# A change to a kernel

A Trainium2 kernel in Tile. Each change is traced through the code before it is run; then its result is given, and at the end why.

## The inputs

From the reference program:

~~~python
D_MODEL = 1024
BATCH = 1
SEQ = 256
DEPTH = 1
POOL_WINDOWS = (2, 4, 8, 16)
POOL_GROUPS = 4
POOL_GC = 64
POOL_W = POOL_GROUPS * POOL_GC
M_HEADS = 4
M_DH = 64
M_W = M_HEADS * M_DH
M_CONV = 4
M_CHUNK = 128
A_HEADS = 8
A_DH = 64
A_W = A_HEADS * A_DH
MOBA_BLOCK = 256
MOBA_TOPK = 3
Q_BLOCK = 128
MIX_W = POOL_W + M_W + A_W
OFF_MQK = POOL_W
OFF_MV = OFF_MQK + 2 * M_W
OFF_MO = OFF_MV + M_W
OFF_MI = OFF_MO + M_W
OFF_MF = OFF_MI + M_HEADS
OFF_A = OFF_MF + M_HEADS
IN_W = OFF_A + 3 * A_W
D_FF = 2816
FFN_CONV = 3
EPS = 1e-6
kernel_name = 'hybrid_pool_mlstm_moba_convffn'
_drawn_inputs = setup_inputs
def setup_inputs(seed: int = 0) -> dict:
    key = jax.random.key(seed)
    ks = jax.random.split(key, 18)
    nrm = jax.random.normal
    f32 = jnp.float32
    return {
        'x': nrm(ks[0], (BATCH, SEQ, D_MODEL), f32),
        'ln1_g': 1.0 + 0.02 * nrm(ks[1], (DEPTH, D_MODEL), f32),
        'w_in': nrm(ks[2], (DEPTH, D_MODEL, IN_W), f32) * D_MODEL ** -0.5,
        'pool_w': nrm(ks[3], (DEPTH, POOL_GROUPS, POOL_GC, POOL_GC), f32) * POOL_GC ** -0.5,
        'pool_scale': 1.0 + 0.1 * nrm(ks[4], (DEPTH, POOL_W), f32),
        'm_conv': nrm(ks[5], (DEPTH, M_CONV, 2 * M_W), f32) * M_CONV ** -0.5,
        'm_b_i': 0.1 * nrm(ks[6], (DEPTH, M_HEADS), f32),
        'm_b_f': jnp.linspace(3.0, 6.0, M_HEADS, dtype=f32)[None, :] + 0.01 * nrm(ks[7], (DEPTH, M_HEADS), f32),
        'm_norm_g': 1.0 + 0.02 * nrm(ks[8], (DEPTH, M_W), f32),
        'a_q_g': 1.0 + 0.02 * nrm(ks[9], (DEPTH, A_DH), f32),
        'a_k_g': 1.0 + 0.02 * nrm(ks[10], (DEPTH, A_DH), f32),
        'w_out': nrm(ks[11], (DEPTH, MIX_W, D_MODEL), f32) * MIX_W ** -0.5,
        'ln2_g': 1.0 + 0.02 * nrm(ks[12], (DEPTH, D_MODEL), f32),
        'w_up': nrm(ks[13], (DEPTH, D_MODEL, 2 * D_FF), f32) * D_MODEL ** -0.5,
        'ffn_conv': nrm(ks[14], (DEPTH, FFN_CONV, 2 * D_FF), f32) * FFN_CONV ** -0.5,
        'w_down': nrm(ks[15], (DEPTH, D_FF, D_MODEL), f32) * D_FF ** -0.5,
    }
def setup_inputs(seed=0):
    import zlib
    import numpy as np
    out = dict(_drawn_inputs(seed))
    spreads = {}
    factors = {'ln1_g': 3.854,
     'm_b_i': 195.212,
     'm_norm_g': 29.081,
     'a_q_g': 8.0,
     'a_k_g': 8.0,
     'ln2_g': 4.284}
    for name, (base, spread) in spreads.items():
        noise = np.random.default_rng([zlib.crc32(name.encode()), seed]).standard_normal(out[name].shape)
        drawn = base * np.exp(spread * noise) if base else spread * noise
        out[name] = __import__('jax').numpy.asarray(drawn.astype(out[name].dtype))
    for name, factor in factors.items():
        out[name] = (out[name] * factor).astype(out[name].dtype)
    return out
~~~

## The kernel

This version passes the check below. Parts that the changes do not touch are left out, as marked.

~~~python
from contextlib import ExitStack
import numpy as np
import concourse.bass as bass
import concourse.tile as tile
from concourse import mybir
from concourse._compat import with_exitstack
F32 = mybir.dt.float32
F32R = mybir.dt.float32r
BF16 = mybir.dt.bfloat16
AF = mybir.ActivationFunctionType
ALU = mybir.AluOpType
AX = mybir.AxisListType
P = 128
S = 256
D = 1024
KT = D // P
NT = S // P
# ... lines 18 to 21 left out
WIN = (2, 4, 8, 16)
# ... lines 23 to 35 left out
PLACE = {
# ... lines 37 to 41 left out
    7): 3.064854, ("sa", 1): 3.1, ("of", 0, 5): 3.25, ("of", 1, 5): 3.3, ("hi", 1, 0): 3.4, ("of", 0, 6): 3.45,
    ("lo", 1, 0): 3.5, ("hi", 1, 1): 3.55, ("lo", 1, 1): 3.6, ("of", 1, 6): 3.65, ("of", 0, 7): 3.7, ("of", 1,
    7): 3.75, ("sa", 2): 3.8, ("sa", 3): 3.85, ("hi", 1, 2): 3.9, ("lo", 1, 2): 3.92, ("h", 3): 3.934091, ("l",
    3): 3.95, ("hi", 1, 3): 4.667, "n1s": 5.06357, "sum": 5.16357, "setup": 5.29657, ("hi", 2, 0): 5.465431,
    "ld": 5.510634, ("lo", 1, 3): 5.56357, "n1g": 6.375886, "n1n": 6.376586, ("lo", 2, 0): 6.442435, ("hi", 2,
    1): 6.443135, ("of", 1): 6.502359, ("vi", 0): 6.667, ("lo", 2, 1): 6.702359, ("hi", 3, 0): 7.751561, ("vi",
    1): 7.8, ("lo", 3, 0): 9.2, ("of", 0): 9.4, "pg": 9.6, "ga": 9.8, "gain": 10.2, "gm": 10.4, "rbt":
    10.465689, "rb": 10.466389, "gs": 10.6, "bm": 10.8, ("hi", 3, 1): 11.2, ("lo", 3, 1): 11.4, ("hi", 4, 0):
    12.6, "br": 12.641628, ("hi", 5, 0): 12.657334, "gc": 12.8, ("hi", 4, 1): 12.891099, ("hi", 5, 1):
    12.891799, ("cz", "mq", 0): 13.25, ("lo", 4, 0): 13.5, ("cz", "mq", 1): 13.667496, "gco": 13.75, ("lo", 5,
    0): 14.5, ("cy", "mq", 0): 16.22563, ("hi", 6, 1): 16.431567, ("cy", "mq", 1): 16.681567, ("hi", 6, 0):
    16.900324, "gce": 17.336131, ("lo", 4, 1): 17.536131, ("ct", "mq", 0): 18.923608, ("lo", 6, 1): 19.123608,
    ("ct", "mq", 1): 19.333, ("lo", 5, 1): 19.356876, ("hi", 7, 0): 19.573608, ("cz", "mk", 0): 19.756439,
    ("hi", 7, 1): 19.974283, ("lo", 6, 0): 20.129047, ("cz", "mk", 1): 20.129747, ("cy", "mk", 0): 20.210096,
    ("cy", "mk", 1): 20.553096, ("ct", "mk", 0): 21.286, ("ct", "mk", 1): 21.429, "sig": 21.571, ("hi", 8, 0):
    21.695816, ("lo", 7, 0): 21.696516, ("si", ("mk", 0)): 21.76009, ("si", ("mq", 0)): 21.857, ("hq", "akA",
    0): 22.557677, ("si", ("mk", 1)): 22.558377, ("si", ("mq", 1)): 22.649106, ("lo", 7, 1): 22.667, ("gg", 1):
    23.363106, "bs": 23.429, ("wt", 3): 23.571, ("wt", 2): 23.714, ("gg", 0): 24.714, ("hq", "aqA", 1):
    24.820418, ("hq", "akA", 1): 24.857, ("plz", 0): 25.071, ("mS", 0): 25.143, ("wt", 0): 25.280511, ("hq",
    "aqA", 0): 25.281211, ("hs", "akA", 0): 25.319364, ("qe", "aqA", 0): 25.338098, ("mS", 1): 25.357, ("hs",
    "akA", 1): 25.429, ("hm", "akA"): 25.5, ("hg", "akA"): 25.571, ("qe", "aqA", 1): 25.740981, ("me", 2):
    25.786, ("me", 0): 25.801288, ("kn", "A"): 25.857, ("ke", "A", 0): 25.929, ("ke", "A", 1): 26.2, ("wt", 1):
    26.4, ("me", 3): 26.539857, ("me", 1): 26.6, ("hi", 10, 0): 26.8, ("plz", 1): 27.671124, ("kT", "A"):
    28.077, ("hi", 8, 1): 28.231, ("ko", "A", 0): 28.308, ("hs", "aqA", 0): 28.385, ("qT", "A"): 28.462, ("hs",
    "aqA", 1): 28.538, ("mN", 0): 28.615, ("qo", "A", 1): 28.692, ("hm", "aqA"): 28.769, ("ko", "A", 1): 28.846,
    ("md", 0): 28.923, ("hg", "aqA"): 29.1, ("lo", 8, 0): 29.2, ("qo", "A", 0): 29.3, ("S", "A", 0): 29.430955,
# ... lines 68 to 101 stand in the diff
PAIRS = {"A": ("akA", "aqA"), "B": ("akB", "aqB"), "V": ("avA", "avB")}
OUT_K = [0, 2, 4, 6]
N_IN = len(IN_UNITS)
N_OUT = len(OUT_K)
N_DOWN = D_FF // 256
U_OUT = N_IN
U_UP = U_OUT + N_OUT
# ... lines 109 to 115 stand in the diff
Q_MC = Q_G2 + KT
Q_PS = Q_MC + 16
Q_GQ = Q_PS + 2
Q_GK = Q_GQ + 1
Q_BI = Q_GK + 1
Q_BF = Q_BI + 1
Q_FC = Q_BF + 1
Q_END = Q_FC + 3 * 2 * NPAIR
@with_exitstack
def kernel_body(
    ctx: ExitStack,
    tc: tile.TileContext,
# ... lines 128 to 134 left out
):
    nc = tc.nc
    cpool = ctx.enter_context(tc.tile_pool(name="cpool", bufs=1))
    wpool = ctx.enter_context(tc.tile_pool(name="wpool", bufs=3))
    first_half = ExitStack()
    tpool = first_half.enter_context(tc.tile_pool(name="tpool", bufs=2))
    dpool = ctx.enter_context(tc.tile_pool(name="dpool", bufs=1, space=bass.MemoryType.DRAM))
    psum = ctx.enter_context(tc.tile_pool(name="psum", bufs=4, space=bass.MemoryType.PSUM))
    mix = ExitStack()
    psum_m = mix.enter_context(tc.tile_pool(name="psum_m", bufs=4, space=bass.MemoryType.PSUM))
    mpool = first_half.enter_context(tc.tile_pool(name="mpool", bufs=1))
    ctx.enter_context(tc.manual_schedule())
# ... lines 147 to 153 stand in the diff
        return psum.tile(shape, F32, tag="aux", name=name, bufs=4)
    hi_t, lo_t, raw_t, home = {}, {}, {}, {}
    more_raw = []
    def unit_cols(u):
        return UMAX if u < N_IN and IN_UNITS[u] in ("vi", "of") else 2048
    s_far, s_raw = {}, {}
    later = [(U_DOWN + i, x) for i in range(N_DOWN) for x in range(1 + (i in SEVEN))]
    def load(u, at=None):
        x = 0
        if u >= U_DOWN:
            if not later:
                return
            u, x = later.pop(0)
        n = 2048 if x else 3 * 512 if u - U_DOWN in SEVEN else unit_cols(u)
        raw = at
        if at is None:
            raw = wpool.tile([P, UMAX], F32, tag="raw", name=f"{('raw', 'sum')[x]}{u}", bufs=RAW_BUFS)
        home[u, x] = at
# ... lines 172 to 180 left out
    def split_hi(u, part, parts):
        if u not in hi_t:
            hi_t[u] = wpool.tile([P, SLOT], F32R, tag="hi", name=f"hi{u}", bufs=HL_BUFS)
        n = unit_cols(u)
        s = slice(part * n // parts, (part + 1) * n // parts)
        nc.scalar.activation(hi_t[u][:, s], raw_t[u][:, s], AF.Copy)
    def split_lo(u, part, parts):
        if u not in lo_t:
            lo_t[u] = wpool.tile([P, SLOT], F32R, tag="lo", name=f"lo{u}", bufs=HL_BUFS)
        n = unit_cols(u)
        s = slice(part * n // parts, (part + 1) * n // parts)
# ... lines 192 to 200 left out
    ones = mpool.tile([P, P], F32, name="ones")
    par = cpool.tile([P, Q_END], F32, name="par")
    con = mpool.tile([P, C_END], F32, name="con")
    nc.gpsimd.memset(ones, 1.0)
    nc.gpsimd.affine_select(ident, ones, [[-1, P]], ALU.is_equal, 0.0, base=0, channel_multiplier=1)
    head = [wpool.tile([P, UMAX], F32, tag="raw", name=f"head{q}", bufs=RAW_BUFS) for q in range(2)]
# ... lines 207 to 211 left out
        return blocks[k // 4][:, k % 4, S:]
    raw_t[1] = wpool.tile([P, UMAX], F32, tag="raw", name="raw1", bufs=RAW_BUFS)
    def first_load(p):
        a, b = PARTS[p]
        c = slice(KT * (a > 0) + HB * a, KT + HB * b)
        d = slice(KT * (0 < a < 4) + HB * (a % 4), KT * (a < 4) + HB * (a % 4 + b - a))
        nc.sync.dma_start(head[a // 4][:, d], xt[:, c])
    for p in range(len(PARTS)):
        first_load(p)
    for a in (0, 4):
        c = slice(a * UMAX // KT, (a + 4) * UMAX // KT)
        nc.sync.dma_start(raw_t[1][:, c], wg[:, c])
# ... lines 224 to 230 stand in the diff
    def table(name):
        nc.scalar.preload_act_table_set(name)
    def hi_lo(hi, lo, src):
        nc.scalar.activation(hi, src, AF.Copy)
        nc.vector.tensor_sub(lo, src, hi.bitcast(F32))
    def rsqrt(v, shape, tag):
        r = tpool.tile(shape, F32, tag=f"{tag}r0", name=f"{tag}r0")
        t = tpool.tile(shape, F32, tag=f"{tag}nt", name=f"{tag}nt")
        nc.scalar.activation(t, v, AF.Ln)
        nc.scalar.activation(r, t, AF.Exp, scale=-0.5)
        nc.vector.scalar_tensor_tensor(t, r, -0.5, r, op0=ALU.mult, op1=ALU.mult)
        nc.vector.tensor_mul(t, t, v)
# ... lines 243 to 247 left out
    def norm_square(t, c, parts, tag):
        if c == 0:
            sst[t] = tpool.tile([P, parts], F32, tag=f"ss{parts}", name=f"{tag}ss{t}")
# ... lines 251 to 253 left out
    def norm_sum(t, tag):
        ss = sst[t]
        v = tpool.tile([P, 1], F32, tag="ssv", name=f"{tag}v{t}")
# ... lines 257 to 260 left out
    def norm_apply(t, tag):
        r = rsqrt(sst[t], [P, 1], "row")
        xn = big(f"{tag}xn{t}")
        for c in range(2):
            s = slice(c * 512, c * 512 + 512)
# ... lines 266 to 272 left out
    def norm_transpose(t, tag):
        if t:
            up_t["r", t] = aux([P, 512], f"upr{t}")
        pts = [aux([P, 3, P], f"{tag}pt{t}_{b}") for b in range(3)]
# ... lines 277 to 279 left out
    def norm_evict(t, pts, g, ks=range(KT)):
        for k in [NORM_ORDER[i] for i in ks]:
            dh = h_hi[:, k, t * P:(t + 1) * P]
            dl = h_lo[:, k, t * P:(t + 1) * P]
            pt = pts[k // 3][:, k % 3, :]
            nc.scalar.activation(dh, pt, AF.Copy, scale=g[:, k:k + 1])
            nc.vector.scalar_tensor_tensor(dl, pt, g[:, k:k + 1], dh.bitcast(F32), op0=ALU.mult, op1=ALU.subtract)
# ... lines 287 to 296 left out
    def product_rows(u, dst, t, ks=range(KT)):
        hw, lw = operand(hi_t, u), operand(lo_t, u)
        ts_ = slice(t * P, (t + 1) * P)
        for two in zip(ks[::2], ks[1::2]):
            for k in two:
                nc.tensor.matmul(dst, h_hi[:, k, ts_], hw[:, k, :], start=k == 0, stop=False)
                nc.tensor.matmul(dst, h_lo[:, k, ts_], hw[:, k, :], start=False, stop=False)
            for k in two:
# ... lines 305 to 313 left out
    h_fb = wpool.tile([P, SLOT], F32, tag="hi", name="h_f", bufs=HL_BUFS)
    h_f = h_fb[:, :KT * S].rearrange("p (k c) -> p k c", c=S)
    sq1 = wpool.tile([P, SLOT], F32, tag="lo", name="sq1", bufs=HL_BUFS)[:, :KT * S]
    sqk = sq1.rearrange("p (k c) -> p k c", c=S)
    rb = mpool.tile([P, S], F32, name="rb")
# ... lines 319 to 321 left out
    def first_hi(q):
        ks = slice(*QUARTERS[q])
        nc.scalar.activation(h_hi[:, ks, :], h_f[:, ks, :], AF.Copy)
    def first_lo(q):
        ks = slice(*QUARTERS[q])
# ... lines 327 to 332 left out
    n1v = tpool.tile([P, NT], F32, tag="n1v", name="n1v")
    def first_square(q):
        ks = slice(*QUARTERS[q])
# ... lines 336 to 346 left out
    def first_factors():
        r = newton("n1")
        for t in range(NT):
            r_t[t] = r[:, t:t + 1]
            diag = mid(f"diag{t}", P)
# ... lines 352 to 358 left out
    def factors():
        nc.scalar.activation(rb, r_t["b"], AF.Copy)
    pieces = {}
    def put(key, f, *after, at=None):
        place = PLACE.get(key, at)
        if place is None:
            place = max(pieces[a][0] for a in after) + STEP
        for a in after:
            assert pieces[a][0] < place, (key, a)
        pieces[key] = (place, f, after)
    mix_hi = mpool.tile([P, KT, S], F32R, name="mix_hi")
    mix_lo = mpool.tile([P, KT, S], F32R, name="mix_lo")
    mask = mpool.tile([P, S], F32, name="mask")
    mb = mpool.tile([P, 3, 4, P], F32, name="mb")
    gg = mpool.tile([P, 1], F32, name="gg")
    v_aug = mpool.tile([P, NT, 4, 65], F32, name="v_aug")
    gates = mpool.tile([P, NT, 8], F32, name="gates")
    gm = mpool.tile([P, NT, 256], F32, name="gm")
    rows = mpool.tile([4, 2, S], F32, name="rows")
    cols = mpool.tile([P, NT, 8], F32, name="cols")
    av = mpool.tile([P, NT, 512], F32, name="av")
    ps_t, sb = {}, {}
# ... lines 381 to 392 left out
    def bulk_pair(name, t, half):
# ... lines 394 to 399 left out
        dst, ts_ = ps_t[name[0], t], slice(t * P, (t + 1) * P)
# ... lines 401 to 415 left out
            nc.tensor.matmul(ps_t["of", t], h_f[:, k, t * P:(t + 1) * P], wk(k), start=k == 0, stop=k == KT - 1)
    def evict_of(t):
        ps = ps_t["of", t]
        nc.scalar.activation(gates[:, t, 4:8], ps[:, 256:260], AF.Copy, scale=r_t[t])
        nc.scalar.activation(gm[:, t, :], ps[:, :256], AF.Copy, scale=r_t[t])
    def evict_vi(t):
        ps = ps_t["vi", t]
        nc.scalar.activation(gates[:, t, 0:4], ps[:, 256:260], AF.Copy, scale=r_t[t])
        nc.scalar.activation(v_aug[:, t, :, :64], ps[:, :256].rearrange("p (h e) -> p h e", e=64), AF.Copy,
                             scale=r_t[t])
    def conv_z(name, j):
        z = tpool.tile([P, S], F32, tag="cz", name=f"{name}z{j}")
        nc.vector.tensor_mul(z, ps_t[name, j], rb)
        sb["z", name, j] = z
    def conv_y(name, j):
        y = mpool.tile([P, S], F32, name=f"{name}T{j}")
        nc.scalar.activation(y, sb["z", name, j], AF.Copy, scale=pcol(Q_MC + (0 if name == "mq" else 2) + j + 12))
        sb[name, j] = y
# ... lines 434 to 441 left out
    def sigmoids():
# ... lines 443 to 445 left out
        for key in QK:
            sb["sg", key] = mid("sg")
# ... lines 448 to 451 left out
    def gate_gain(t):
        nc.vector.tensor_mul(gm[:, t, :], gm[:, t, :], con[:, C_MN:C_MN + 256])
    def guess(key, v, shape, tag):
# ... lines 455 to 457 left out
        nc.scalar.activation(r, t, AF.Exp, scale=-0.5)
# ... lines 459 to 465 left out
    def head_squares(name, t):
        sq = mid(f"{name}sq{t}")
        nc.scalar.activation(sq, ps_t[name, t], AF.Square, scale=r_t[t])
        sb["sq", name, t] = sq
    def head_sums(name, t):
        if t == 0:
            sb["ss", name] = tpool.tile([P, NT, 4], F32, tag=name[:2] + "ss", name=f"{name}ss")
# ... lines 473 to 479 left out
    def evict_q(name, t):
        q = mid(f"{name}{t}")
        nc.scalar.activation(q, ps_t[name, t], AF.Copy, scale=r_t[t])
# ... lines 483 to 490 left out
    def evict_k(g, t):
        k = mid(f"kn{g}{t}")
# ... lines 493 to 496 left out
    def qk_t(name):
        pt = aux([P, 2, S], f"{name}T")
        for j in range(2):
            for t in range(NT):
                nc.tensor.transpose(pt[:, j, t * P:(t + 1) * P], sb["row", name, t][:, j * P:(j + 1) * P], ident)
        ps_t["T", name] = pt
    def qk_out(name, j):
        y = mpool.tile([P, S], F32, name=f"{name}T{j}")
        nc.scalar.activation(y, ps_t["T", name][:, j, :], AF.Copy, scale=gg if name[1] == "k" else 1.0)
        sb[name, j] = y
    def evict_av(name, t):
        c = 256 * (name == "avB")
        nc.scalar.activation(av[:, t, c:c + 256], ps_t[name, t], AF.Copy, scale=r_t[t])
# ... lines 510 to 517 left out
    def gate_logs():
        fa = mid("fa")[:4, :]
        nc.scalar.activation(fa, ps_t["pg"][:, 1, :], AF.Abs, bias=b_f)
        nc.scalar.activation(fa, fa, AF.Exp, scale=-1.0)
        nc.scalar.activation(fa, fa, AF.Ln, bias=1.0)
        sb["fa"] = fa
    def gate_min():
        sb["mn"] = mid("mn")[:4, :]
        nc.vector.tensor_scalar(sb["mn"], ps_t["pg"][:, 1, :], b_f, 0.0, op0=ALU.add, op1=ALU.min)
    def gate_scans():
        mr = mid("mr", 384)[:4, :]
        nc.vector.tensor_tensor_scan(gc, sb["mn"], sb["fa"], 0.0, op0=ALU.add, op1=ALU.subtract)
        nc.vector.scalar_tensor_tensor(ar, ps_t["pg"][:, 0, :], b_i, gc, op0=ALU.add, op1=ALU.subtract)
        nc.vector.tensor_tensor_scan(mr[:, P:], ar, ar, 0.0, op0=ALU.max, op1=ALU.max)
        nc.vector.tensor_copy(mr[:, :P], mr[:, S:])
        nc.vector.tensor_add(gc, gc, mr[:, P:])
        sb["mr"] = mr
    def spread_max():
        sb["far"] = dpool.tile([3, 4, P], F32, name="far")
        nc.sync.dma_start(sb["far"].rearrange("b h c -> h b c"), sb["mr"].rearrange("h (b c) -> h b c", c=P))
# ... lines 538 to 550 left out
    def gate_cols_exp():
        nc.scalar.activation(cols[:, :, 4:8], ps_t["mcols"][:, :, 4:8], AF.Exp, scale=-1.0)
    def decay(h):
        e = mb[:, :, h, :]
        nc.scalar.activation(e[:, 1:], e[:, 1:], AF.Exp, bias=cols[:, 0, h:h + 1], scale=-1.0)
        nc.scalar.activation(e[:, 0], e[:, 0], AF.Exp, bias=cols[:, 1, h:h + 1], scale=-1.0)
        sb["wt", h] = e
    def mscore_t(j):
# ... lines 559 to 561 left out
        for s, o in ((0, slice(1, 3)), (1, 0)):
            for half in range(2):
                hs = slice(64 * half, 64 * half + 64)
                nc.tensor.matmul(ps_t["mS", 2 * j + half][:, o], k[hs, s * P:(s + 1) * P], q[hs, s * P:],
# ... lines 566 to 579 left out
    def mnum(t):
        pn = ps_t["num", t]
        num, den = pn[:, :, :64], pn[:, :, 64]
        rho = tpool.tile([P, 4], F32, tag="rho", name=f"rho{t}")
# ... lines 584 to 586 left out
        hm = mid(f"hm{t}").rearrange("p (h e) -> p h e", e=64)
        nc.vector.tensor_tensor(hm, num, rho.unsqueeze(2).to_broadcast([P, 4, 64]), op=ALU.mult)
        sb["hm", t] = hm
    def mnum_squares(t):
        sq = mid(f"hsq{t}").rearrange("p (h e) -> p h e", e=64)
        nc.scalar.activation(sq, sb["hm", t], AF.Square)
        sb["hsq", t] = sq
    def mnum_sums(t):
        v = tpool.tile([P, 4], F32, tag="hv", name=f"hv{t}")
# ... lines 596 to 598 left out
    def mnum_guess(t):
        guess(("hm", t), sb["hv", t], [P, 4], "hm")
    def mnorm(t):
        hm, r = sb["hm", t], newton(("hm", t))
        nc.vector.tensor_tensor(hm, hm, r.unsqueeze(2).to_broadcast([P, 4, 64]), op=ALU.mult)
        hf = hm.rearrange("p h e -> p (h e)")
        nc.vector.tensor_mul(hf, hf, gm[:, t, :])
        sb["hf", t] = hf
    def mout_t(t):
        pt = aux([P, 2, P], f"hmT{t}")
        for j in range(2):
            nc.tensor.transpose(pt[:, j, :], sb["hf", t][:, j * P:(j + 1) * P], ident)
        ps_t["hmT", t] = pt
    def out_hi(dst, key):
        nc.scalar.activation(mix_hi[dst], ps_t[key], AF.Copy)
    def out_lo(dst, key):
        nc.vector.tensor_sub(mix_lo[dst], ps_t[key], mix_hi[dst].bitcast(F32))
    spans = ((0, slice(0, P)), (1, slice(P, 384)))
    def score_t(g, j):
        q, k = sb["aq" + g, j], sb["ak" + g, j]
        pss = [aux([P, 384], f"S{g}{j}{half}") for half in range(2)]
        for o, t in ((slice(0, P), slice(0, P)), (slice(P, 384), slice(P, S))):
            for half in range(2):
                hs = slice(64 * half, 64 * half + 64)
                nc.tensor.matmul(pss[half][:, o], q[hs, t], k[hs, :t.stop], start=True, stop=True)
        ps_t["S", g, j] = pss
    def prob_max(g, j):
        pss, rq = ps_t["S", g, j], sb["rq", g]
        mx = tpool.tile([P, 2, NT], F32, tag="mx", name=f"mx{g}{j}")
        pr = big(f"pr{g}{j}")[:, :768].rearrange("p (h c) -> p h c", c=384)
        sb["pr", g, j] = pr
        for half in range(2):
            for t, s in spans:
                nc.vector.tensor_tensor_reduce(pr[:, half, s], pss[half][:, s], mask[:, P - P * t:], 1.0, 3 * NEG,
                                               op0=ALU.add, op1=ALU.max, accum_out=mx[:, half, t:t + 1])
        for half in range(2):
            nc.vector.scalar_tensor_tensor(mx[:, half, :], mx[:, half, :], -1.0, rq[:, :, 2 * j + half],
                                           op0=ALU.mult, op1=ALU.mult)
        sb["mx", g, j] = mx
    def prob_exp(g, j):
        pr, rq, mx = sb["pr", g, j], sb["rq", g], sb["mx", g, j]
        sm = tpool.tile([P, 2, NT], F32, tag="sm", name=f"sm{g}{j}")
        for half in range(2):
            for t, s in spans:
                nc.scalar.activation(pr[:, half, s], pr[:, half, s], AF.Exp, bias=mx[:, half, t:t + 1],
                                     scale=rq[:, t, 2 * j + half:2 * j + half + 1],
# ... lines 645 to 651 left out
    def prob_div_act(g, j):
        pr, sm = sb["pr", g, j]
        for t, s in spans:
            nc.scalar.activation(pr[:, 0, s], pr[:, 0, s], AF.Copy, scale=sm[:, 0, t:t + 1])
    def probs_t(g, j, half):
        pr = sb["pr", g, j][0]
        pt = aux([P, 384], f"PT{g}{j}{half}")
        for c in range(0, 384, P):
            nc.tensor.transpose(pt[:, c:c + P], pr[:, half, c:c + P], ident)
        ps_t["PT", g, j, half] = pt
    def probs_sb(g, j, half):
        p = mid(f"pts{g}{j}{half}", 384)
        if half:
            nc.vector.tensor_copy(p, ps_t["PT", g, j, half])
        else:
            nc.scalar.activation(p, ps_t["PT", g, j, half], AF.Copy)
        sb["PT", g, j, half] = p
    def attn_t(g, j):
        tix = 2 * (g == "B") + j
        po = aux([P, S], f"O{g}{j}")
        for s in range(2):
            for half in range(2):
                hd = slice((2 * tix + half) * 64, (2 * tix + half) * 64 + 64)
                o, pts = po[64 * half:64 * half + 64, :], sb["PT", g, j, half]
                if s == 0:
                    nc.tensor.matmul(o, av[:, 0, hd], pts[:, :S], start=True, stop=False)
                else:
# ... lines 679 to 700 stand in the diff
        nc.tensor.matmul(py, con[:, C_PW + j * P:C_PW + (j + 1) * P], sb["pld", j], start=True, stop=True)
        ps_t["ply", j] = py
    def pool_hi(j):
        nc.scalar.activation(mix_hi[:, j, :], ps_t["ply", j], AF.Copy, scale=pcol(Q_PS + j))
    def pool_lo(j):
        nc.vector.scalar_tensor_tensor(mix_lo[:, j, :], ps_t["ply", j], pcol(Q_PS + j),
                                       mix_hi[:, j, :].bitcast(F32), op0=ALU.mult, op1=ALU.subtract)
    acc = {}
    def rows_product(u, lhs, kk, first, last, t, cs=(0, 1), ks=(0, 1), sub=(0, 512)):
        hw = hi_t[u][:, :2048].rearrange("p (k c) -> p k c", c=D)
        lw = lo_t[u][:, :2048].rearrange("p (k c) -> p k c", c=D)
        tok = slice(t * P, (t + 1) * P)
# ... lines 713 to 724 left out
    def residual(t, c):
        s = slice(c * 512, c * 512 + 512)
        nc.vector.tensor_add(xs[:, t, s], acc[t, c], xs[:, t, s])
    def do(f, *a):
        return lambda: f(*a)
    NP = len(PARTS)
    for p in range(NP):
        put(("f", p), do(first_full, p), at=2 * p - 11)
        for t in range(NT):
            put(("of", t, p), do(of_rows, t, p), ("f", p), *([("of", t, p - 1)] if p else []),
                *([("of", 0, p)] if t else [("of", 1, p - 1)] if p else []), at=2 * p - 9.5 + 0.2 * t)
    for q in range(4):
        f = [("f", p) for p in range(*QUARTERS[q])]
        put(("h", q), do(first_hi, q), *f, at=2 * q - 8.5)
        put(("l", q), do(first_lo, q), ("h", q), at=2 * q - 8)
    for q in range(4):
        put(("hi", 1, q), do(split_hi, 1, q, 4), at=(-0.5, 0, 4.4, 4.5)[q])
        put(("lo", 1, q), do(split_lo, 1, q, 4), ("hi", 1, q), at=(0.5, 1, 4.45, 4.55)[q])
    for q in range(4):
        put(("sq", q), do(first_square, q), at=2 * q - 8.45)
    put("ld", next_loads, ("of", 1, NP - 1), *((n, q) for n in ("h", "l", "sq") for q in range(4)), at=0.5)
    for n in range(4):
        put(("sa", n), do(first_add, n),
            *((("sq", 2 * n), ("sq", 2 * n + 1)) if n < 2 else (("sa", 0), ("sa", 1)) if n == 2 else (("sa", 2),)),
            at=(-5.5, -1.2, -1, 3.94)[n])
    put("n1s", first_sums_t, ("sa", 3), at=4.55)
    put("sum", first_mean, "n1s", at=4.65)
    n = 4
    done, part = {}, {}
    for name in IN_UNITS[1:]:
        two = name[0] in PAIRS
        f = bulk_pair if two else bulk_rows if name == "vi" else bulk_cols
        order = [(0, 0), (0, 1), (1, 0), (1, 1)]
        for j, half in sorted(order, key=lambda o: o[::-1]) if two or name == "vi" else order:
            put(("b", n), do(f, name, j, half), at=n)
            for m in PAIRS[name[0]] if two else (name,):
# ... lines 761 to 764 left out
    for i, t in OUT_ORDER:
        for k in range(2):
            put(("b", n), do(w_out, i, t, k), at=n)
            done["wo", i, t] = ("b", n)
            n += 1
    for c in range(2):
        for i in (2, 3):
            for k in range(2):
                put(("b", n), do(w_out, i, 1, k, (c,)), at=n)
# ... lines 774 to 776 left out
    for u in range(2, U_UP + 2):
        for q in range(2):
            at = SPLITS[h] if h < len(SPLITS) else SPLITS[-1] + 2 * (h - len(SPLITS) + 1)
            put(("hi", u, q), do(split_hi, u, q, 2), at=at)
            put(("lo", u, q), do(split_lo, u, q, 2), ("hi", u, q), at=at + 1)
            h += 1
    put("n1g", lambda: guess("n1", n1v, [P, NT], "n1"), "sum", at=4.7)
    put("n1n", do(first_factors), "n1g", at=4.8)
# ... lines 785 to 787 left out
        put(("of", t), do(evict_of, t), "n1n", ("of", t, NP - 1))
        put(("vi", t), do(evict_vi, t), "n1n", done["vi", t])
    put("setup", setup, at=8.2)
    put("gain", setup_gain, at=8.2)
    put("pg", gates_t, ("of", 0), ("of", 1), ("vi", 0), ("vi", 1))
    put("ga", gate_logs, "pg")
    put("gm", gate_min, "pg")
    put("gs", gate_scans, "ga", "gm")
    put("bm", spread_max, "gs")
    put("br", spread_back, "bm")
    put("bs", mask_max, "br")
    put("gc", gate_cols_t, "gs")
    put("gco", gate_cols, "gc")
# ... lines 801 to 807 stand in the diff
        for j in range(2):
            put(("cz", name, j), do(conv_z, name, j), "rb", done[name, j])
            put(("cy", name, j), do(conv_y, name, j), ("cz", name, j))
            put(("ct", name, j), do(conv_taps, name, j), ("cy", name, j))
    put("sig", sigmoids, ("of", 0), ("of", 1), *(("ct", *k) for k in QK))
    for k in QK:
        put(("si", k), do(silu, k), "sig")
    for t in range(NT):
        put(("gg", t), do(gate_gain, t), "sig")
    for h in range(4):
        put(("wt", h), do(decay, h), "bs", "gco")
    for j in range(2):
# ... lines 820 to 822 left out
    for t in range(NT):
        put(("mN", t), do(mnum_t, t), *(("me", h) for h in range(4)), ("vi", 0), ("vi", 1), "setup")
        put(("md", t), do(mnum, t), ("mN", t), "gce")
        put(("mq2", t), do(mnum_squares, t), ("md", t))
        put(("mr", t), do(mnum_sums, t), ("mq2", t))
        put(("ml", t), do(mnum_guess, t), ("mr", t))
        put(("mn", t), do(mnorm, t), ("ml", t), ("gg", t))
        put(("mT", t), do(mout_t, t), ("mn", t))
        dst = (slice(None), slice(2, 4), slice(t * P, (t + 1) * P))
        put(("mh", t), do(out_hi, dst, ("hmT", t)), ("mT", t))
        put(("mlo", t), do(out_lo, dst, ("hmT", t)), ("mh", t))
    for g in "AB":
        for name in ("ak" + g, "aq" + g):
            for t in range(NT):
                put(("hq", name, t), do(head_squares, name, t), "n1n", done[name, t])
                put(("hs", name, t), do(head_sums, name, t), ("hq", name, t))
                if name[1] == "q":
                    put(("qe", name, t), do(evict_q, name, t), "n1n", done[name, t])
            put(("hm", name), do(head_mean, name), ("hs", name, 0), ("hs", name, 1))
            put(("hg", name), do(head_guess, name), ("hm", name))
        put(("kn", g), do(k_norm, g), ("hg", "ak" + g))
        for t in range(NT):
            put(("ke", g, t), do(evict_k, g, t), ("kn", g))
        put(("qn", g), do(q_norm, g), ("hg", "aq" + g))
        put(("kT", g), do(qk_t, "ak" + g), ("ke", g, 0), ("ke", g, 1))
        put(("qT", g), do(qk_t, "aq" + g), ("qe", "aq" + g, 0), ("qe", "aq" + g, 1))
        for j in range(2):
            put(("ko", g, j), do(qk_out, "ak" + g, j), ("kT", g), "gain")
            put(("qo", g, j), do(qk_out, "aq" + g, j), ("qT", g))
        for j in range(2):
            put(("S", g, j), do(score_t, g, j), ("ko", g, j), ("qo", g, j), "setup")
            put(("mx", g, j), do(prob_max, g, j), ("S", g, j), ("qn", g))
            put(("ex", g, j), do(prob_exp, g, j), ("mx", g, j))
            put(("dv", g, j), do(prob_div, g, j), ("ex", g, j))
            put(("da", g, j), do(prob_div_act, g, j), ("dv", g, j))
            for half in range(2):
                put(("PT", g, j, half), do(probs_t, g, j, half), ("dv", g, j) if half else ("da", g, j))
                put(("pt", g, j, half), do(probs_sb, g, j, half), ("PT", g, j, half))
    for t in range(NT):
        for g in "AB":
            put(("av", g, t), do(evict_av, "av" + g, t), "n1n", done["av" + g, t])
    for g in "AB":
        for j in range(2):
            tix = 2 * (g == "B") + j
            dst = (slice(None), 4 + tix, slice(None))
            put(("O", g, j), do(attn_t, g, j), ("pt", g, j, 0), ("pt", g, j, 1), ("av", g, 0), ("av", g, 1))
            put(("oh", g, j), do(out_hi, dst, ("O", g, j)), ("O", g, j))
            put(("ol", g, j), do(out_lo, dst, ("O", g, j)), ("oh", g, j))
# ... lines 871 to 878 left out
    made = ((("pll", 0), ("pll", 1)), (("mlo", 0), ("mlo", 1)), (("ol", "A", 0), ("ol", "A", 1)),
            (("ol", "B", 0), ("ol", "B", 1)))
    for n in range(4, n_end):
        if n < 8:
            half = part[n][1]
            need(("b", n), *(("lo", 1, q) for q in range(2 * half, 2 * half + 2)),
                 *(("l", q) for q in range(2 * half + 2)))
        elif n < 44:
            need(("b", n), ("lo", *part[n]))
        elif n < 56:
            i, t = OUT_ORDER[(n - 44) // 2]
            need(("b", n), ("lo", U_OUT + i, n % 2), *(made[i][t:t + 1] if i == 1 else made[i]))
# ... lines 891 to 896 left out
    put("n2a", lambda: [norm2_add(0, 0), norm2_add(0, 1), norm_scale(0, "n2")], done["wo", 3, 0],
        at=n_end - 4 + 0.5)
    put("n2t", do(norm2_transpose, 0), "n2a", at=n_end - 2 + 0.3)
    put("n2e", lambda: norm_evict(0, n2[0], g2), "n2t", at=n_end - 2 + 0.5)
    put("n2r", do(residual, 1, 0), ("b", n_end - 5), "n2a", at=n_end - 2 + 0.4)
    put("n2f", do(split_hi, U_UP + 2, 0, 4), ("hi", U_UP + 1, 1), at=n_end - 1 + 0.4)
    put("n2b", do(norm_square, 1, 0, 2, "n2"), "n2r", "n2e", at=n_end - 1 + 0.5)
# ... lines 904 to 906 left out
    def up_rows(t, ks):
        if t == 0 and ks[0] == 0:
            up_t["r", t] = mm([P, 512], f"upr{t}")
        ts_ = slice(t * P, (t + 1) * P)
# ... lines 911 to 917 left out
    def up_rows_out(t):
        up_r[t] = a_sv[:, 2 * t:2 * t + 2, :].rearrange("p j t -> p (j t)")
        nc.scalar.activation(up_r[t], up_t["r", t], AF.Copy)
# ... lines 921 to 940 left out
    fpool = ctx.enter_context(tc.tile_pool(name="fpool", bufs=1))
# ... lines 942 to 944 left out
    slot = {2 * i + k: 2 * n + k for n, i in enumerate(SEVEN) for k in range(2)}
    upool = ctx.enter_context(tc.tile_pool(name="upool", bufs=1))
    def pair(name):
        return upool.tile([P, 2 * S], F32, tag="pair", name=name, bufs=3)
    def one(name):
        return upool.tile([P, S], F32, tag="one", name=name, bufs=4)
    for n in range(MORE_RAW):
        more_raw.append(upool.tile([P, 2048], F32, name=f"more_raw{n}"))
# ... lines 953 to 963 left out
    psum_u = ctx.enter_context(tc.tile_pool(name="psum_u", bufs=2, space=bass.MemoryType.PSUM))
    def up(i, half):
        u = U_UP + i
        w = operand((hi_t, lo_t)[half], u)
        if half == 0:
            up_t[i] = psum_u.tile([P, 2, 2 * S], F32, tag="up", name=f"up{i}", bufs=2)
# ... lines 970 to 977 left out
    def up_sum(i):
        ps = up_t[i]
        zl = pair(f"zl{i}").rearrange("p (j t) -> p j t", t=S)
        nc.scalar.activation(zl, ps[:, :, S:], AF.Copy)
# ... lines 982 to 984 left out
    def up_last(i):
        for j in range(2):
            n = 10 + 2 * i + j
            y_t[i, j] = one(f"fy{i}{j}") if i > 1 else a_sv[:, n, :]
            nc.scalar.activation(y_t[i, j], up_t[i][j], AF.Copy, scale=pcol(Q_FC + i + NPAIR * j + 4 * NPAIR))
# ... lines 990 to 1002 left out
    def up_out_hi(i):
        n = P if i in slot and i % 2 == 0 else S
        nc.scalar.activation(a_hi[:, i, :n], y_t[i, 1][:, :n], AF.Copy)
# ... lines 1006 to 1010 left out
    def far_step(i, n):
        b = w[U_DOWN + i].rearrange("p (b c) -> p b c", c=512)
        at, src, block = ((slice(0, 1), b, 0), (slice(1, 3), b, 2), (slice(3, 4), b, 1), (slice(0, 2), b, 3),
                          (slice(2, 3), s_far[i], 0), (slice(3, 4), s_far[i], 2))[n]
        nc.gpsimd.dma_start(s_far[i][:, at, :], src[:, block:block + 1, :].to_broadcast([P, at.stop - at.start, 512]),
# ... lines 1016 to 1096 left out
    def down_seven(i):
        if i == SEVEN[0]:
            for a, b in ((1, 5), (6, 7)):
                m = psum_u.tile([P, 2, 2 * S], F32, tag="up", name=f"m{a}{b}", bufs=2)
# ... lines 1101 to 1108 left out
    def half_hl(h, l, src, s):
        nc.scalar.activation(h[:, s], src, AF.Copy)
        nc.vector.tensor_sub(l[:, s], src, h[:, s].bitcast(F32))
    def sums(i):
        u = U_DOWN + i
        raw, s = raw_t[u], s_raw[i]
        hi_t[u], p_hi[i] = (wpool.tile([P, SLOT], F32R, tag="hi", name=f"{n}{u}", bufs=HL_BUFS) for n in ("hi", "ph"))
        lo_t[u], p_lo[i] = (wpool.tile([P, SLOT], F32R, tag="lo", name=f"{n}{u}", bufs=HL_BUFS) for n in ("lo", "pl"))
# ... lines 1117 to 1119 left out
        halves = slice(0, 768), slice(768, 1536)
        if d:
            d[0]()
        nc.scalar.activation(hi_t[u][:, halves[0]], raw[:, halves[0]], AF.Copy)
        nc.vector.tensor_sub(lo_t[u][:, halves[0]], raw[:, halves[0]], hi_t[u][:, halves[0]].bitcast(F32))
        yield
        nc.scalar.activation(hi_t[u][:, halves[1]], raw[:, halves[1]], AF.Copy)
# ... lines 1127 to 1134 left out
        half_hl(p_hi[i], p_lo[i], s[:, :D], slice(0, D))
        hi_lo(*s_hl[i], a_sv[:, 2 * n:2 * n + 2, :].rearrange("p k t -> p (k t)"))
        half_hl(p_hi[i], p_lo[i], s[:, D:2048], slice(D, 2 * D))
        load_next(u, 1)
        yield
    def prepare(i):
        if i in SEVEN:
            for _ in sums(i):
# ... lines 1143 to 1146 left out
    def combine():
        x = [[xs[:, t, c * 512:c * 512 + 512] for c in range(2)] for t in range(NT)]
        m1, v = pair("m1"), pair("mv")
        nc.scalar.activation(m1, m_t[1], AF.Copy)
# ... lines 1151 to 1158 left out
    def finish(t, c, sub=(0, 512), queue=nc.sync):
        s = slice(c * 512 + sub[0], c * 512 + sub[1])
# ... lines 1161 to 1165 left out
    first = sums(SEVEN[0])
# ... lines 1167 to 1177 left out
    for i in range(N_DOWN):
        pairs.append(pairs[-1] + 1 + (i in SEVEN))
    ready = 3
    for i in range(LAST[0]):
        while ready < N_DOWN and pairs[ready + 1] - HL_BUFS <= pairs[i]:
# ... lines 1183 to 1200 left out
    for h, (sub, queue) in enumerate((((0, 256), nc.scalar), ((256, 512), nc.sync))):
        acc[1, 1] = psum_u.tile([P, 2, 2 * S], F32, tag="up", name=f"tail{h}", bufs=2)[:, 0]
# ... lines 1203 to 1205 left out
def _units(w_in, w_out, w_up, w_down):
    off = {"mq": 256, "mk": 512, "aqA": 1288, "aqB": 1544, "akA": 1800, "akB": 2056, "avA": 2312, "avB": 2568,
# ... lines 1208 to 1214 left out
    w = np.zeros((N_UNITS, P, 2048), np.float32)
    for u, n in enumerate(IN_UNITS):
        if n in off:
            w[u] = cols(w_in[:, off[n]:off[n] + 256])
        elif n[0] in PAIRS:
            r = slice(512 * int(n[1]), 512 * int(n[1]) + 512)
            w[u] = quad(np.concatenate([w_in[r, off[m]:off[m] + 256] for m in PAIRS[n[0]]], 1))
    wf = np.concatenate([w_in[:, 1024:1280], w_in[:, 1284:1288]], 1)
    wg = cols(np.concatenate([w_in[:, 768:1024], w_in[:, 1280:1284]], 1))
    for i, kk in enumerate(OUT_K):
        w[U_OUT + i] = rows(w_out[kk * P:(kk + 2) * P])
    up = [np.concatenate([w_up[:, i * P:(i + 1) * P], w_up[:, D_FF + i * P:D_FF + (i + 1) * P]], 1)
          for i in range(NPAIR)]
    for i in range(2):
        w[U_UP + i] = quad(np.concatenate(up[:2], 1)[512 * i:512 * i + 512])
# ... lines 1230 to 1236 left out
def _params(v):
    p = np.zeros((P, Q_END), np.float32)
    p[:, Q_G2:Q_G2 + KT] = v["ln2_g"][0].reshape(KT, P).T
    p[:, Q_MC:Q_MC + 16] = v["m_conv"][0].reshape(16, P).T
    p[:, Q_PS:Q_PS + 2] = v["pool_scale"][0].reshape(2, P).T
    p[:64, Q_GQ] = p[64:, Q_GQ] = v["a_q_g"][0]
    p[:64, Q_GK] = p[64:, Q_GK] = v["a_k_g"][0]
    p[:4, Q_BI] = v["m_b_i"][0]
    p[:4, Q_BF] = v["m_b_f"][0]
    p[:, Q_FC:Q_FC + 6 * NPAIR] = v["ffn_conv"][0].reshape(6 * NPAIR, P).T
    return p
def _xt(v, wf):
    b = np.concatenate([v["x"][0].T.reshape(KT, P, S), wf.reshape(KT, P, HB - S)], 2)
    return np.ascontiguousarray(np.concatenate([v["ln1_g"][0].reshape(KT, P).T,
# ... lines 1251 to 1261 stand in the diff
    return c
def kernel(**inputs):
    import concourse.bacc as _bacc
    import concourse.tile as _tile
    from concourse.bass_utils import run_bass_kernel_spmd as _run
    v = {k: np.asarray(a) for k, a in inputs.items()}
    w, wf, wg = _units(v["w_in"][0], v["w_out"][0], v["w_up"][0], v["w_down"][0])
    arrays = {
        "in_x": v["x"][0], "in_w": w, "in_wg": wg, "in_xt": _xt(v, wf), "in_params": _params(v),
        "in_consts": _consts(v),
    }
    nc = _bacc.Bacc("TRN2", target_bir_lowering=False, num_devices=1)
    args = [nc.dram_tensor(n, a.shape, F32, kind="ExternalInput").ap() for n, a in arrays.items()]
    args.append(nc.dram_tensor("out_y", (S, D), F32, kind="ExternalOutput").ap())
# ... lines 1276 to 1279 left out
~~~

## The check

Each version is built for the chip and then run in the instruction-level simulator with its race detector on. The run must end, and the outputs must be finite and agree with the reference within bounds. A version can fail by a data race, a semaphore race, a deadlock, NaN or inf, wrong values, a read of memory that it has not written, or a refusal by the build. The simulator fills memory that was never written with NaN and refuses most reads of bytes that still belong to an earlier tile. Tile gives a tile its slot at its first write; tiles of one tag take their slots in the order in which the code first writes them, while other ready work may be reordered; a deadlock over slots is found when the kernel is built. The race detector takes semaphore waits and drains, with what follows from them, as order. Queue order serves between TensorE's matmuls and transposes, except in the row-tile case below; on another engine it does not order a compute instruction's write after an earlier compute instruction's read, whatever the distance. It also counts as data races, when nothing orders them, two engines on one PSUM bank and 32-partition quadrant, reads included; two matmuls from different row tiles of one tiling mode into one bank and quadrant; and two Pool instructions in which different Q7 cores both read or both write the same 16 partitions, the cores being counted from each operand's start partition. A wait on an engine's compute instruction covers its earlier compute instructions. Most reads of SBUF or PSUM bytes last written under another tensor's name are refused, padding included.

## Change 1, to the kernel above

~~~diff
--- before.py
+++ after.py
@@ -68,34 +68,34 @@
     ("qn", "A"): 29.7, ("mx", "A", 0): 29.8, ("hi", 9, 0): 29.819585, ("hi", 9, 1): 29.837926, ("S", "A", 1):
     29.850134, ("mx", "A", 1): 29.9, ("lo", 8, 1): 30.125, ("lo", 9, 0): 30.25, ("mN", 1): 30.375, ("ex", "A",
     0): 30.625, ("md", 1): 30.875, ("ex", "A", 1): 31.5, ("dv", "A", 1): 32.2, ("mq2", 1): 32.4, ("lo", 9, 1):
-    32.877487, ("mq2", 0): 33.333, ("mr", 1): 33.733215, ("mr", 0): 33.975695, ("ml", 1): 34.286, ("hi", 11, 0):
-    34.344179, ("dv", "A", 0): 34.344879, ("lo", 10, 0): 34.429, ("hq", "akB", 0): 34.451695, ("qe", "aqB", 0):
-    34.571, ("hs", "akB", 0): 34.613683, ("mn", 1): 34.714, ("qe", "aqB", 1): 35.222, ("da", "A", 0): 35.333,
-    ("hq", "akB", 1): 35.556, ("hs", "akB", 1): 35.667, ("ml", 0): 35.750007, ("hm", "akB"): 35.778, ("hq",
-    "aqB", 1): 35.889, ("lo", 11, 0): 36.083, ("hq", "aqB", 0): 36.167, ("PT", "A", 0, 1): 36.25, ("qT", "B"):
-    36.333, ("pt", "A", 0, 1): 36.483143, ("ply", 1): 36.5, ("hg", "akB"): 36.542704, ("kn", "B"): 36.543404,
-    ("hs", "aqB", 0): 36.833, ("ke", "B", 0): 36.917, ("hi", 11, 1): 37.167, ("ke", "B", 1): 37.5, ("qo", "B",
-    0): 37.567146, ("hi", 10, 1): 37.567846, ("plh", 1): 37.667, ("pll", 1): 37.833, ("hs", "aqB", 1): 38.333,
-    ("PT", "A", 0, 0): 38.5, ("mT", 1): 38.667, ("mn", 0): 38.785611, ("kT", "B"): 39.111, ("qo", "B", 1):
-    39.222, ("mh", 1): 39.405301, ("hi", 12, 1): 39.464752, ("ko", "B", 0): 39.499666, ("mlo", 1): 39.556,
-    ("lo", 10, 1): 39.667, ("hi", 13, 1): 39.778, ("pt", "A", 0, 0): 40.129899, ("hi", 13, 0): 40.667, ("ply",
-    0): 41.01191, ("hm", "aqB"): 41.167, ("lo", 11, 1): 41.5, ("hg", "aqB"): 41.640284, ("S", "B", 0):
-    41.676097, ("ko", "B", 1): 41.842097, ("qn", "B"): 42.080097, ("hi", 12, 0): 42.152097, ("av", "A", 0):
-    42.214, ("mx", "B", 0): 42.286, ("PT", "A", 1, 1): 42.357, ("da", "A", 1): 42.399139, ("lo", 13, 0): 42.429,
-    ("mT", 0): 42.571, ("mh", 0): 42.643, ("mlo", 0): 42.714, ("plh", 0): 42.786, ("pll", 0): 42.857, ("av",
-    "B", 0): 42.929, ("ex", "B", 0): 43.2, ("pt", "A", 1, 1): 43.4, ("PT", "A", 1, 0): 43.6, ("av", "B", 1):
-    44.066788, ("S", "B", 1): 44.121934, ("lo", 12, 0): 44.333, ("mx", "B", 1): 44.667, ("pt", "A", 1, 0): 45.5,
-    ("av", "A", 1): 45.947298, ("O", "A", 0): 46.25, ("O", "A", 1): 46.375, ("hi", 14, 1): 46.625, ("lo", 14,
-    1): 46.829552, ("lo", 12, 1): 46.875, ("ex", "B", 1): 48.333, ("dv", "B", 1): 48.667, ("oh", "A", 1):
-    49.333, ("dv", "B", 0): 49.867136, ("ol", "A", 1): 50.077, ("da", "B", 1): 50.154, ("PT", "B", 1, 0):
-    50.231, ("hi", 14, 0): 50.308, ("lo", 13, 1): 50.385, ("da", "B", 0): 50.462, ("PT", "B", 0, 0): 50.538,
-    ("oh", "A", 0): 50.846, ("PT", "B", 0, 1): 50.905698, ("ol", "A", 0): 50.923, ("PT", "B", 1, 1): 50.982698,
-    ("pt", "B", 0, 0): 51.1, ("lo", 14, 0): 51.169245, ("pt", "B", 1, 1): 51.2, ("pt", "B", 0, 1): 51.242237,
-    ("pt", "B", 1, 0): 51.3, ("hi", 16, 0): 51.4, ("O", "B", 0): 51.6, ("lo", 16, 0): 51.7, ("hi", 15, 0):
-    51.868274, ("O", "B", 1): 51.9, ("lo", 15, 0): 52.333, ("oh", "B", 0): 52.667, ("oh", "B", 1): 53.25, ("ol",
-    "B", 1): 53.5, ("ol", "B", 0): 53.75, ("hi", 16, 1): 57.06196, ("hi", 15, 1): 58.81196, ("lo", 16, 1):
-    59.06196, ("lo", 15, 1): 59.31196, "n2a": 61.227888, "n2t": 61.561888, "n2r": 62.144888, "n2f": 62.5, "n2e":
-    62.75, "n2b": 63.05,
+    32.877487, ("pla", 0): 33., ("mq2", 0): 33.333, ("mr", 1): 33.733215, ("mr", 0): 33.975695, ("pla", 1): 34.,
+    ("ml", 1): 34.286, ("hi", 11, 0): 34.344179, ("dv", "A", 0): 34.344879, ("lo", 10, 0): 34.429, ("hq", "akB",
+    0): 34.451695, ("qe", "aqB", 0): 34.571, ("hs", "akB", 0): 34.613683, ("mn", 1): 34.714, ("qe", "aqB", 1):
+    35.222, ("da", "A", 0): 35.333, ("hq", "akB", 1): 35.556, ("hs", "akB", 1): 35.667, ("ml", 0): 35.750007,
+    ("hm", "akB"): 35.778, ("hq", "aqB", 1): 35.889, ("lo", 11, 0): 36.083, ("hq", "aqB", 0): 36.167, ("PT",
+    "A", 0, 1): 36.25, ("qT", "B"): 36.333, ("pt", "A", 0, 1): 36.483143, ("ply", 1): 36.5, ("hg", "akB"):
+    36.542704, ("kn", "B"): 36.543404, ("hs", "aqB", 0): 36.833, ("ke", "B", 0): 36.917, ("hi", 11, 1): 37.167,
+    ("ke", "B", 1): 37.5, ("qo", "B", 0): 37.567146, ("hi", 10, 1): 37.567846, ("plh", 1): 37.667, ("pll", 1):
+    37.833, ("hs", "aqB", 1): 38.333, ("PT", "A", 0, 0): 38.5, ("mT", 1): 38.667, ("mn", 0): 38.785611, ("kT",
+    "B"): 39.111, ("qo", "B", 1): 39.222, ("mh", 1): 39.405301, ("hi", 12, 1): 39.464752, ("ko", "B", 0):
+    39.499666, ("mlo", 1): 39.556, ("lo", 10, 1): 39.667, ("hi", 13, 1): 39.778, ("pt", "A", 0, 0): 40.129899,
+    ("hi", 13, 0): 40.667, ("ply", 0): 41.01191, ("hm", "aqB"): 41.167, ("lo", 11, 1): 41.5, ("hg", "aqB"):
+    41.640284, ("S", "B", 0): 41.676097, ("ko", "B", 1): 41.842097, ("qn", "B"): 42.080097, ("hi", 12, 0):
+    42.152097, ("av", "A", 0): 42.214, ("mx", "B", 0): 42.286, ("PT", "A", 1, 1): 42.357, ("da", "A", 1):
+    42.399139, ("lo", 13, 0): 42.429, ("mT", 0): 42.571, ("mh", 0): 42.643, ("mlo", 0): 42.714, ("plh", 0):
+    42.786, ("pll", 0): 42.857, ("av", "B", 0): 42.929, ("ex", "B", 0): 43.2, ("pt", "A", 1, 1): 43.4, ("PT",
+    "A", 1, 0): 43.6, ("av", "B", 1): 44.066788, ("S", "B", 1): 44.121934, ("lo", 12, 0): 44.333, ("mx", "B",
+    1): 44.667, ("pt", "A", 1, 0): 45.5, ("av", "A", 1): 45.947298, ("O", "A", 0): 46.25, ("O", "A", 1): 46.375,
+    ("hi", 14, 1): 46.625, ("lo", 14, 1): 46.829552, ("lo", 12, 1): 46.875, ("ex", "B", 1): 48.333, ("dv", "B",
+    1): 48.667, ("oh", "A", 1): 49.333, ("dv", "B", 0): 49.867136, ("ol", "A", 1): 50.077, ("da", "B", 1):
+    50.154, ("PT", "B", 1, 0): 50.231, ("hi", 14, 0): 50.308, ("lo", 13, 1): 50.385, ("da", "B", 0): 50.462,
+    ("PT", "B", 0, 0): 50.538, ("oh", "A", 0): 50.846, ("PT", "B", 0, 1): 50.905698, ("ol", "A", 0): 50.923,
+    ("PT", "B", 1, 1): 50.982698, ("pt", "B", 0, 0): 51.1, ("lo", 14, 0): 51.169245, ("pt", "B", 1, 1): 51.2,
+    ("pt", "B", 0, 1): 51.242237, ("pt", "B", 1, 0): 51.3, ("hi", 16, 0): 51.4, ("O", "B", 0): 51.6, ("lo", 16,
+    0): 51.7, ("hi", 15, 0): 51.868274, ("O", "B", 1): 51.9, ("lo", 15, 0): 52.333, ("oh", "B", 0): 52.667,
+    ("oh", "B", 1): 53.25, ("ol", "B", 1): 53.5, ("ol", "B", 0): 53.75, ("hi", 16, 1): 57.06196, ("hi", 15, 1):
+    58.81196, ("lo", 16, 1): 59.06196, ("lo", 15, 1): 59.31196, "n2a": 61.227888, "n2t": 61.561888, "n2r":
+    62.144888, "n2f": 62.5, "n2e": 62.75, "n2b": 63.05,
 }
 SPLITS = (4.6, 5.6, 7.6, 9.6, 10.6, 11.6, 12.6, 13.6, 14.6, 16.6)
 IN_UNITS = ["of", "vi", "mq", "mk", "A0", "A1", "pool", "B0", "B1", "V0", "V1"]
@@ -109,7 +109,8 @@
 U_DOWN = U_UP + NPAIR
 N_UNITS = U_DOWN + N_DOWN
 C_RCNT = 0
-C_MN = C_RCNT + 2 * S
+C_INV = C_RCNT + 2 * 16
+C_MN = C_INV + 2
 C_PW = C_MN + 256
 C_END = C_PW + 2 * P
 Q_G2 = 0
@@ -147,7 +148,7 @@
     def big(name):
         return tpool.tile([P, D], F32, tag="big", name=name, bufs=3)
     def mid(name, n=S):
-        return tpool.tile([P, 384], F32, tag="mid", name=name, bufs=7)[:, :n]
+        return tpool.tile([P, 384], F32, tag="mid", name=name, bufs=5)[:, :n]
     def mm(shape, name):
         return psum_m.tile(shape, F32, tag="mm", name=name, bufs=4)
     def aux(shape, name):
@@ -224,7 +225,6 @@
     load(2)
     nc.sync.dma_start(par, params)
     nc.sync.dma_start(con, consts)
-    rcnt = con[:, :C_MN].rearrange("p (j c) -> p j c", c=S)
     g2 = par[:, Q_G2:Q_G2 + KT]
     def pcol(c):
         return par[:, c:c + 1]
@@ -679,22 +679,28 @@
                     nc.tensor.matmul(o[:, P:], av[:, 1, hd], pts[:, S:], start=False, stop=True)
         ps_t["O", g, j] = po
     def pool_z(j):
-        z = mid(f"plz{j}", 16 + S)
-        nc.gpsimd.memset(z[:, :16], 0.0)
+        z, *two = [mpool.tile([P, 16 + S], F32, name=f"pl{n}{j}") for n in "zab"]
+        for tile_ in (z, *two):
+            nc.gpsimd.memset(tile_[:, :16], 0.0)
         nc.vector.tensor_mul(z[:, 16:], ps_t["pool", j], rb)
-        low, high = WIN[2 * j], WIN[2 * j + 1]
-        cur, width = z, 1
-        while width < high:
-            nxt = mid(f"plz{j}{width}", 16 + S)
-            nc.gpsimd.memset(nxt[:, :16], 0.0)
-            r = slice(0, P) if 2 * width <= low else slice(64, P)
-            nc.gpsimd.tensor_add(nxt[r, 16:], cur[r, 16:], cur[r, 16 - width:16 + S - width])
-            if 2 * width > low:
-                nc.gpsimd.tensor_copy(nxt[:64, 16:], cur[:64, 16:])
-            cur, width = nxt, 2 * width
-        d = mid(f"pld{j}")
-        nc.gpsimd.tensor_mul(d, cur[:, 16:], rcnt[:, j, :])
-        nc.gpsimd.tensor_sub(d, d, z[:, 16:])
+        sums, width = [z], 1
+        for n in range(2 + 2 * j):
+            r = slice(64 * (n == 1 + 2 * j), P)
+            cur = sums[-1]
+            sums.append(two[n % 2])
+            nc.gpsimd.tensor_add(two[n % 2][r, 16:], cur[r, 16:], cur[r, 16 - width:16 + S - width])
+            width *= 2
+        sb["plz", j], sb["pls", j] = z, sums[-2:]
+        for h in range(2):
+            r = slice(64 * h, 64 * h + 64)
+            few = sums[h - 2][r, 16:32]
+            nc.gpsimd.tensor_mul(few, few, con[r, C_RCNT + 16 * j:C_RCNT + 16 * j + 16])
+    def pool_mean(j):
+        d = sb["pls", j][1][:, 16:]
+        for h in range(2):
+            r = slice(64 * h, 64 * h + 64)
+            nc.scalar.activation(d[r, :], sb["pls", j][h][r, 16:], AF.Copy, scale=con[r, C_INV + j:C_INV + j + 1])
+        nc.gpsimd.tensor_sub(d, d, sb["plz", j][:, 16:])
         sb["pld", j] = d
     def pool_t(j):
         py = aux([P, S], f"ply{j}")
@@ -801,7 +807,8 @@
     put("gce", gate_cols_exp, "gc")
     for j in range(2):
         put(("plz", j), do(pool_z, j), "rb", "setup", done["pool", j])
-        put(("ply", j), do(pool_t, j), ("plz", j), at=(27.9, 23.9)[j])
+        put(("pla", j), do(pool_mean, j), ("plz", j))
+        put(("ply", j), do(pool_t, j), ("pla", j), at=(27.9, 23.9)[j])
         put(("plh", j), do(pool_hi, j), ("ply", j))
         put(("pll", j), do(pool_lo, j), ("plh", j))
     for name in ("mq", "mk"):
@@ -1251,11 +1258,12 @@
                                                 b.transpose(1, 0, 2).reshape(P, KT * HB)], 1))
 def _consts(v):
     c = np.zeros((P, C_END), np.float32)
-    t = np.arange(S) + 1.0
+    t = np.arange(16) + 1.0
     for g in range(4):
-        b = C_RCNT + S * (g // 2)
+        b = C_RCNT + 16 * (g // 2)
         r = slice(64 * (g % 2), 64 * (g % 2) + 64)
-        c[r, b:b + S] = 1.0 / np.minimum(t, WIN[g])
+        c[r, b:b + 16] = WIN[g] / np.minimum(t, WIN[g])
+        c[r, C_INV + g // 2] = 1.0 / WIN[g]
         b = C_PW + P * (g // 2) + 64 * (g % 2)
         c[r, b:b + 64] = v["pool_w"][0, g]
     c[:, C_MN:C_MN + 256] = v["m_norm_g"][0][None]
~~~

### Trace

1. The hunks, in order.
   - `PLACE`: adds `("pla", 0): 33.` and `("pla", 1): 34.`; the remaining keys are re-wrapped.
   - Constants: `C_RCNT` holds 32 columns and `C_INV` two. `C_MN` = 34, `C_PW` = 290, `C_END` = 546 (was 1024).
   - `mid`: `bufs=7` becomes `bufs=5`, 1536 bytes per slot and partition.
   - `rcnt` view: removed.
   - `pool_z`: three `mpool` tiles `[P, 272]` per j; Pool adds and two half-partition Pool multiplies.
   - `pool_mean`: new; two ACT copies with a scale, one Pool subtract.
   - `put`: `pla` stands between `plz` and `ply`.
   - `_consts`: short tables and inverse windows.

2. Are the sums right? For j=0, n=0 gives `a` = z + z shifted 1 on all partitions. n=1 gives `b` = a + a shifted 2 on `slice(64, P)`. `sums[-2:]` is [a, b], windows 2 and 4. For j=1, n=0..3 write a(2), b(4), a(8), b(16), the last on rows 64 up. Again [a, b] hold windows 8 and 16 on the right halves. The largest shift reads column 8, inside the zeroed 16.

3. Are the means right? `few` is scaled by `WIN[g] / np.minimum(t, WIN[g])` on the first 16 columns, after which the factor is 1. `pool_mean` then multiplies by `1.0 / WIN[g]` from `C_INV + j`. Rows 0–63 of `d` come from `a`, rows 64–127 from `b` in place, and z is subtracted. This equals the old mean minus z; `_consts` fills the same columns.

4. Is anything read unwritten? In j=0, rows 0–63 of `b` beyond the pad are unwritten until ACT writes `d[r, :]` for h=0, and the first read is the later subtract. Pads of z, a and b are memset before the first add. The names `plz0`, `pla0`, `plb0` and their j=1 twins are distinct. Operands are all SBUF for Pool, and the PSUM read `ps_t["pool", j]` stays on VectorE.

5. Space: six tiles of 1088 bytes add 6528; `mid` gives back 3072 and `con` 1912. The net is about +1.5 KiB before padding. The total cannot be formed from the printed pools.

6. Pool cores: the h=1 multiply starts at partition 64, and the memsets of `plz` 1 cover all partitions of other tiles with no data dependence on it. The Trainium skill says consecutive Pool instructions are no barrier between Q7 cores. If the detector counts cores from the start partition over partitions alone, the pair is a race when nothing orders it. The bytes are disjoint, so this stays a possible race, not a settled one.

7. Does `mid` with five slots still serve its users? The old pool tiles left this tag, so the remaining users are counted by place:
   - 22.558 `hq akA 0`: sq (freed by `hs` 25.319).
   - 24.820 `hq aqA 1`: sq (freed by `hs` 28.538).
   - 24.857 `hq akA 1`: sq (freed by `hs` 25.429).
   - 25.281 `hq aqA 0`: sq (freed by `hs` 28.385). Four live.
   - 25.319 frees one; 25.338 `qe aqA 0` takes one, freed by `qT A` 28.462. Four live.
   - 25.429 frees one; 25.741 `qe aqA 1` takes one, also held to `qT A`. Four live.
   - 25.929 `ke A 0`: `mid("knA0")`, held to `kT A` 28.077. Five live.
   - 26.2 `ke A 1`: `mid("knA1")`, the sixth.

   The bodies of `head_sums`, `evict_q` and `evict_k` are partly left out; the lifetimes follow from `sb["sq", name, t]`, `sb["row", name, t]` in `qk_t` and the `put` dependencies.

8. Was this so with seven? The old `pld0` was also held from 25.071 to `ply` 0 at 41.0, so the count at 26.2 was six plus one, exactly seven. Moving the pool tiles out frees that one long-held slot here, while the change removes two.

9. Who can free a slot for `knA1`? The live five are sq aqA 1, sq aqA 0, q 0, q 1 and kn 0. `kT A` needs `("ke", g, 1)` itself. `qT A` comes after `kT A` on TensorE. That leaves `hs aqA 0` at 28.385 and `hs aqA 1` at 28.538, placed after `ke A 1`.

10. Can `hs aqA 0` run before `ke A 1`? If both are on VectorE, the earlier one blocks the later in its FIFO. If `evict_k` is on ACT, then `("wt", 1)` at 26.4, an ACT `Exp`, is behind it. `("me", 1)` at 26.6 presumably consumes that decay and holds VectorE, though its lines are left out. If the sums were on Pool, the `plz` 1 adds at 27.67 wait for VectorE's `tensor_mul(z[:, 16:], ...)`, again behind. Under program order, which `tc.manual_schedule()` suggests, the wait is circular. Reordering `hs aqA` ahead of the blocked write would close it: its squares are already written, so that work is ready.

11. Later places: near 37.5, `ke B 1` would be a sixth too (hm 0, hm 1, sq aqB 1, pt A 0 1, kn B 0). There `mT` 1 at 38.667 precedes `kT B` at 39.111 on TensorE and can free hm 1. That place is less certain to stick.

12. Weighing: the arithmetic, the tables and the new reads hold. The first fault met is the `mid` tag at `ke A 1`, where six tiles are needed with five slots and every release lies later in the order; the build would find that cycle before simulation. A builder that lets the ready `hs aqA` overtake would escape it, and the Pool pair of step 6 would remain. The forecast is a deadlock over slots.

Verdict before the run: it deadlocks (chance of passing: 30 in 100).

### Result

The version deadlocked.

~~~text
DeadlockException: Deadlock detected!
Tile raw12_769 (needed by I-770, InstDMACopy from kernel.py::179) is waiting for a slot of tag 'raw' of pool 'wpool' (bufs=4); all of that tag's slots are held by raw10_467, raw11_534, raw8_448, raw9_473.
Tile knA1_641 (needed by I-642, InstTensorTensor from kernel.py::493) is waiting for a slot of tag 'mid' of pool 'tpool' (bufs=5); all of that tag's slots are held by aqA0_603, aqA1_617, aqAsq0_599, aqAsq1_564, knA0_626.
If the tiles on a line above must be live at the same time, raise bufs= for their tag or give some of them another tag.
  line 1284, in kernel: with _tile.TileContext(nc) as tc:
~~~

## Trying a fix

Step 9 holds. The `mid` line of the message gives bufs=5 and waiting `knA1_641`, with exactly its five holders: `aqA0_603`, `aqA1_617`, `aqAsq0_599`, `aqAsq1_564`, `knA0_626`. The `raw` line (`raw12_769`, bufs=4) is likely a consequence. A sixth slot is needed; `ke B 1` needs it too.

~~~diff
--- before.py
+++ after.py
@@ -149,5 +149,5 @@
         return tpool.tile([P, D], F32, tag="big", name=name, bufs=3)
     def mid(name, n=S):
-        return tpool.tile([P, 384], F32, tag="mid", name=name, bufs=5)[:, :n]
+        return tpool.tile([P, 384], F32, tag="mid", name=name, bufs=6)[:, :n]
     def mm(shape, name):
         return psum_m.tile(shape, F32, tag="mm", name=name, bufs=4)
@@ -680,5 +680,6 @@
         ps_t["O", g, j] = po
     def pool_z(j):
-        z, *two = [mpool.tile([P, 16 + S], F32, name=f"pl{n}{j}") for n in "zab"]
+        z = tpool.tile([P, 16 + S], F32, tag="cz", name=f"plz{j}")
+        two = [mpool.tile([P, 16 + S], F32, name=f"pl{n}{j}") for n in "ab"]
         for tile_ in (z, *two):
             nc.gpsimd.memset(tile_[:, :16], 0.0)
~~~

Six slots hold both squares, both q rows and both kn rows until `kT A`; the group B peak by place is also six. Moving the two z tiles to the finished `cz` slots saves 2176 bytes and widens two slots by 128, so the 1536-byte sixth slot is paid for. Risks: a left-out late user of `cz` or `mid`, unprinted padding, and the Pool pair of step 6. The old code had similar half-partition adds and passed, so passing is likelier. Chance of passing: 76 in 100.

The patched version passed the check.

The run confirms that six `mid` slots and the moved z tiles build and pass in simulation, though not on a chip. The patch cures the fault and keeps most of the change, giving up one slot of the cut and two `mpool` tiles. "`ke B 1` needs it too" goes too far: by place it is sixth, but `mT` 1 might free one. That `cz` is "finished" rests on left-out lines; neither hunk was tested alone.

## Why change 1 failed

The case is decided by the check's rule that a tile gets its slot at its first write and that a deadlock over slots is found when the kernel is built. Before the change these lines were protected by `bufs=7`. The cut to `bufs=5` took one slot more than the departure of the pool tiles gave back at this place. No program came out of the failing build.

On a chip. The build stops while the instructions are being ordered, so no program exists and nothing reaches a chip.

The trace in hindsight. Step 7 decided it: its count of "the sixth" at 26.2 recounts correctly. Step 9's list of late releases holds too.

Step 10 rested on guesses about engines and on left-out lines ("presumably consumes"); the result settles its open question, since the ready `hs aqA` did not overtake. The engine of the blocked `InstTensorTensor` is still not printed.

The two half-partition multiplies of step 6 stand in the patched version as well, unflagged there. Step 11's later place was never reached in the failing build, and with six slots it does not block. The 6528, 3072 and 1912 bytes of step 5 recount correctly.

To carry over. When a change moves tiles out of a tag and lowers its `bufs=`, list the tag's remaining tiles by place with first write and last read, and compare the highest count with the new number. A count above it is a deadlock only where no holder can be freed without something ordered behind the blocked write; otherwise the write just waits. Taking out one long-held tile did not pay for two slots here.
